# A change to a kernel

A Trainium2 kernel in raw Bass. Each change is traced through the code before it is run; then its result is given, and at the end why.

## The inputs

From the reference program:

~~~python
D_MODEL = 1024
BATCH = 1
SEQ = 512
DEPTH = 2
N_META = 16
MLA_HEADS = 8
Q_LORA = 384
KV_LORA = 256
QK_NOPE = 64
QK_ROPE = 32
V_HEAD = 64
ROPE_THETA = 10000.0
Q_BLOCK = 128
HG_HEADS = 4
HG_KDIM = 128
HG_VDIM = 128
HG_CHUNK = 64
D_FF = 2816
EPS = 1e-6
NEG_BIG = -1e30
F_MIN = 1e-20
MLA_WIDTH = MLA_HEADS * V_HEAD
HG_FWIDTH = HG_HEADS * HG_KDIM
HG_WIDTH = HG_HEADS * HG_VDIM
IN_SPLITS = (Q_LORA, KV_LORA, QK_ROPE, HG_FWIDTH, HG_FWIDTH, HG_WIDTH, HG_WIDTH, D_MODEL, D_MODEL)
D_IN = sum(IN_SPLITS)
DEPTH_2 = 1
SSM_WIDTH = D_MODEL // 2
SSM_GROUP = 16
SSM_GROUPS = SSM_WIDTH // SSM_GROUP
SSM_STATE = 64
N_HEADS = 8
HEAD_DIM = 64
ATTN_WIDTH = N_HEADS * HEAD_DIM
KV_DIM = HEAD_DIM
IDX_HEADS = 4
IDX_DIM = 64
INDEX_TOPK = 256
N_BRANCH = 2
D_FF_2 = -(-8 * D_MODEL // (3 * 256)) * 256
RMS_EPS = 1e-6
DT_MIN = 1e-3
DT_MAX = 1e-1
IN_SIZES = (SSM_WIDTH, ATTN_WIDTH, KV_DIM, KV_DIM, IDX_HEADS * IDX_DIM, IDX_DIM, IDX_HEADS, N_BRANCH * D_MODEL)
def setup_inputs(seed=0):
    out = dict(first_inputs(seed))
    for name, value in second_inputs(seed + 1).items():
        if name != "x":
            out[name + "_2"] = value
    return out
def setup_inputs(seed=0):
    import zlib
    import numpy as np
    out = dict(_drawn_inputs(seed))
    spreads = {}
    factors = {'ffn1_norm': 3.308,
     'mix_norm': 3.058,
     'q_norm': 8.0,
     'kv_norm': 8.0,
     'hg_lb_raw': 2.827,
     'hg_norm': 4.759,
     'ffn2_norm': 3.972,
     'norm1_g_2': 4.723,
     'A_re_2': 64.0,
     'A_im_2': 36.392,
     'log_dt_2': 36.976,
     'B_re_2': 51.296,
     'B_im_2': 51.168,
     'C_re_2': 51.352,
     'C_im_2': 51.816,
     'b_glu_2': 44.317,
     'q_norm_g_2': 8.0,
     'k_norm_g_2': 8.0,
     'idx_k_norm_g_2': 7.672,
     'norm2_g_2': 3.569}
    for name, (base, spread) in spreads.items():
        noise = np.random.default_rng([zlib.crc32(name.encode()), seed]).standard_normal(out[name].shape)
        drawn = base * np.exp(spread * noise) if base else spread * noise
        out[name] = __import__('jax').numpy.asarray(drawn.astype(out[name].dtype))
    for name, factor in factors.items():
        out[name] = (out[name] * factor).astype(out[name].dtype)
    return out
~~~

## The kernel

This version passes the check below. Parts that the changes do not touch are left out, as marked.

~~~python
from contextlib import ExitStack
import numpy as np
import concourse.bass as bass
from concourse import mybir
F32 = mybir.dt.float32
F32R = mybir.dt.float32r
I32 = mybir.dt.int32
ALU = mybir.AluOpType
ACT = mybir.ActivationFunctionType
AX = mybir.AxisListType.X
P = 128
D = 1024
KD = D // P
N_META, SEQ = 16, 512
T1 = N_META + SEQ
DEPTH = 2
EPS = 1e-6
HEADS = 8
# ... lines 19 to 22 left out
HG = 4
DFF = 2816
FT = DFF // P
SEGS = (8, 8, 6)
GRP, STATE, PCH = 32, 64, 16
CH = 8
NCH = SEQ // CH
# ... lines 30 to 36 left out
U_UKV = U_UQ + 6
U_HG = U_UKV + 8
# ... lines 39 to 57 left out
SPL, PAIRS = 4, 2
AHEAD = 3
TT1 = [(0, 16)] + [(16 + 128 * i, 128) for i in range(4)]
TT2 = [(128 * i, 128) for i in range(4)]
C_ID, C_CAUSAL, C_ROT, C_SWAP, C_BD, C_ONES = (128 * i for i in range(6))
# ... lines 63 to 67 left out
C_PH = C_KIDX + CH + 1
C_EPS = C_PH + 6
NCONST = C_EPS + 4
V_GAIN = 0
# ... lines 72 to 81 left out
    def __init__(self, eng, sem):
        self.eng, self.sem, self.base, self.count = eng, sem, 0, 0
# ... lines 84 to 87 left out
def build(nc, a, out):
    with ExitStack() as ctx:
# ... lines 90 to 97 left out
        xh = at("xh", [P, KD, T1], F32R)
        xl = at("xl", [P, KD, T1], F32R)
# ... lines 100 to 109 left out
        HF = at("HF", [P, HG, T1], F32, oa + 8 * T1 * 4)
# ... lines 111 to 113 left out
        rstd = at("rstd", [P, T1])
# ... lines 115 to 135 left out
        R = at("R", [P, 13120])
# ... lines 137 to 140 left out
        ident, causal, rotm, swap, bd64, ones = (cc(o) for o in (C_ID, C_CAUSAL, C_ROT, C_SWAP, C_BD, C_ONES))
        eps = con[:, C_EPS:C_EPS + 4]
        mask_i = con[:, C_MASK:C_MASK + 1024].bitcast(I32).rearrange("p (l t) -> p l t", l=8)
        pair = [ctx.enter_context(nc.psum_tensor(f"pair{i}", [P, 2, 512], F32)) for i in range(PAIRS)]
        aux45 = ctx.enter_context(nc.psum_tensor("aux45", [P, 2, 512], F32))
        aux67 = ctx.enter_context(nc.psum_tensor("aux67", [P, 2, 512], F32))
        bank = [aux45[:, 0, :], aux45[:, 1, :], aux67[:, 0, :], aux67[:, 1, :]]
# ... lines 148 to 150 left out
        S = {n: ctx.enter_context(nc.semaphore(n)) for n in ("apart s5v_in gate_sig gates_in split_hi split_done gemm_done evacuated norm_act x_ready ss_done rms_done rstd_ok "
                  "silu_done a_done ahi_done a_ready sig_done m_done mhi_done m_ready consts_in params_in "
                  "dve_step act_step cur_ok rot_done rope_ready rope_copied vt_done vt_copied "
                  "hg_act s5_pre kd_ready lv_done merged_lv kq_ready kht_done kht_copied ds_done s_ready o_done o_evac "
                  "hgsq hgss hgrms yb_in ybhi yo_ready oth "
                  "u_perm u_out u_in s5_par tab_ok wt_done wt_copied mk_done mk_copied toep_in x_done z_ok zs_done st_ok "
# ... lines 157 to 163 left out
        def U(l, k, i=0):
            return (B2 + k if l is None else l * LAYER + k) + i * 4
        def apart(eng):
            eng.sem_inc(S["apart"], 1)
        def halves(ap, th):
            return ap.rearrange("p (a t) -> p a t", a=2)
        def psum_pair(k, th):
            return pair[k % PAIRS][:, :, 0:th]
# ... lines 172 to 175 left out
        ROPED = (SQ, SQA, A32)
        HSQ, HRMS = (SQ, SQA), (GS, SG)
# ... lines 178 to 183 left out
        vtok = R[:, 8448:11008].rearrange("p (c v) -> p c v", c=5)
        oT = R[:, 11008:13120].rearrange("p (j t) -> p j t", j=4)
# ... lines 186 to 208 left out
        WW = [W, spare[:, 0:1024].rearrange("p (g k c) -> p g k c", g=8, k=CH)]
        EE = [E, R[:, 5120:6272].rearrange("p (g k c) -> p g k c", g=8, k=CH + 1)]
        bt = spare[:, 1024:2080]
        WT = R[:, 9344:10368].rearrange("p (g r) -> p g r", g=8)
        TO = R[:, 10368:11392].rearrange("p (g r) -> p g r", g=8)
        MK = R[0:PCH, 11392:12416].rearrange("p (g r) -> p g r", g=8)
# ... lines 215 to 224 left out
        relb = [ybuf, z_out]
        negq = [negr[:, 64 * i * (i + 1):64 * (i + 1) * (i + 2)] for i in range(4)]
        negm = [negt[:, 64 * i * (i + 1):64 * (i + 1) * (i + 2)] for i in range(4)]
# ... lines 228 to 260 stand in the diff
                return 0, 0, None
            return st - c0, st + sz - c0, causalr[:, :] if sz == P else causal[0:sz, 0:sz]
        def mask2(i, c0, c1):
# ... lines 264 to 266 left out
        def _(sp):
            def load(l, k, src, kt, i=0):
                sp.wait_ge(S["gemm_done"], U(l, k, i) + 1)
                apart(sp)
                sp.dma_start(raw[:, k % SPL, 0:kt * P].rearrange("p (k m) -> p k m", k=kt), src).then_inc(raw_loaded[k % SPL], 16)
            def cols(w, l, k0, kt, c0):
                if l is None:
                    v = w[k0 * P:(k0 + kt) * P, :].rearrange("(k p) m -> p k m", p=P)
# ... lines 275 to 321 left out
        def _(pool):
            pool.sem_inc(S["gemm_done"], SPL)
            pool.sem_inc(S["evacuated"], PAIRS)
# ... lines 325 to 354 left out
            def tables(b):
                for tab, na, nb, xr, xi, kn in ((WW[b % 2], 0, 1, Dr, Di, CH), (EE[b % 2], 2, 3, Cr, Ci, CH + 1)):
                    for g0, n in ((0, 8),) if kn == CH else ((0, 4), (4, 4)):
                        sh = [P, n, kn, PCH]
                        gs = slice(8 * b + g0, 8 * b + g0 + n)
                        part, t = tab[:, g0:g0 + n], bt[:, 0:n * kn * PCH].rearrange("p (g k c) -> p g k c", g=n, k=kn)
# ... lines 361 to 364 left out
                        add = nc.gpsimd.tensor_tensor(part, part, t, ALU.add)
# ... lines 366 to 380 left out
            for _ in first:
                pass
            for b in range(4):
# ... lines 384 to 389 left out
                for _ in tables(b + 1) if b < 3 else ():
                    pass
            run(None, U_GLU, [4] * 4, 1)
            run(None, U_PROJ2, [4] * 4, 4)
            run(None, U_WO2, [KD] * 4, 2)
# ... lines 395 to 406 stand in the diff
                        norm_sum(*sums)
                    for n, (w, x) in enumerate(((wh, xs[0]), (wh, xs[1]), (wl, xs[0]))):
                        for h in range(2):
# ... lines 410 to 416 stand in the diff
                for h in range(2):
                    mm = nc.tensor.matmul(pa[:, h, 0:T // 2], ones, tm(SQA)[:, h * (T // 2):(h + 1) * (T // 2)],
                                          start=True, stop=True)
                mm.then_inc(S["ss_done"], 1)
            def ffn(l, ub, fi, x0, T, nrm):
                th = T // 2
                k, f0 = ub, 0
                for g, nf in enumerate(SEGS):
                    peel = 0
                    if g == 0:
                        peel = 1
                        for j in range(4):
                            gemm(l, k + j, KD, (xh, xl), th,
                                 ready=(lambda kk: (S["x_ready"], x0 + kk + 1)) if j == 0 else None,
                                 sums=(nrm, T) if j == 0 else None)
                    with pe.Fori(0, nf // 2 - peel) as i:
                        for j in range(4):
                            gemm(l, k + 4 * peel + j, KD, (xh, xl), th, i)
                    k += 2 * nf
                    with pe.Fori(0, KD // 4) as i:
                        for j in range(4):
                            gemm(l, k + j, nf, (ah, al), th, i,
                                 ready=(lambda kk, f0=f0: (S["a_ready"], fi * FT + f0 + kk + 1)) if j == 0 else None)
                    k += KD
                    f0 += nf
            def proj(l, ub, y, th, yr):
                with pe.Fori(0, KD // 4) as i:
                    for j in range(4):
                        gemm(l, ub + j, 4, y, th, i, ready=(lambda kk: (S["yo_ready"], yr + kk + 1)) if j == 0 else None)
            def wo(l, ub, th, m0):
                with pe.Fori(0, KD // 4) as i:
# ... lines 448 to 454 stand in the diff
                    i, h = divmod(n, HEADS)
# ... lines 456 to 467 stand in the diff
                        if msk is not None:
                            mm = nc.tensor.matmul(b[0:sz, m0:m1], identr[:, :] if sz == P else ident[0:sz, 0:sz], msk, start=False, stop=True)
                    mm.then_inc(sm["s_done"], 1)
# ... lines 471 to 477 stand in the diff
                    i, h = divmod(n, HEADS)
# ... lines 479 to 498 stand in the diff
                        ks, kn = tt[x]
                        mm = nc.tensor.matmul(bank[3][0:sz, h * 64:h * 64 + 64], ptbuf[n % 2][0:kn, x, 0:sz], v_of(x, kn, h),
                                              start=(x == 0), stop=(x == i))
                    mm.then_inc(sm["pv_done"], 1)
                def turn_out(i):
                    st, sz = tt[i]
                    pe.wait_ge(sm["osb_ok"], base * len(tt) + i + 1)
                    round_free()
                    for j in range(4):
                        mm = nc.tensor.transpose(bank[2][:, j * 128:j * 128 + sz], osb[0:sz, j * 128:(j + 1) * 128], ident[0:sz, 0:sz])
                    mm.then_inc(sm["pt_done"], 1)
                scores(0)
                for n in range(A.n):
                    if n + 1 < A.n:
                        scores(n + 1)
# ... lines 514 to 519 stand in the diff
                        turn_out((n - 2) // HEADS)
                values(A.n - 1)
                turn_out(len(tt) - 1)
            def v_turns(src, base):
                for i, (st, sz) in enumerate(TT1):
                    r = base + i
                    if i >= 2:
                        pe.wait_ge(S["vt_copied"], r - 1)
                    for j in range(4):
                        mm = nc.tensor.transpose(bank[2 + i % 2][0:sz, j * 128:(j + 1) * 128], src(j, st, sz), ident)
                    mm.then_inc(S["vt_done"], 1)
            with pe.Fori(0, DEPTH) as l:
# ... lines 532 to 534 left out
                for j in range(KQ + KKV):
                    gemm(l, U_C + j, KD, (xh, xl), th, ready=(lambda kk: (S["x_ready"], xb + kk + 1)) if j == 0 else None,
                         sums=(xb + KD, T1) if j == 0 else None)
# ... lines 538 to 543 left out
                def rotate(u, pa=aux45, src=SG):
                    pe.wait_ge(S["evacuated"], U(l, u) + 1 + PAIRS)
                    for h in range(2):
                        mm = nc.tensor.matmul(pa[:, h, 0:th], rotm, tm(src)[:, h * th:(h + 1) * th], start=True, stop=True)
                    mm.then_inc(S["rot_done"], 1)
                rotate(U_C + 5)
                gemm(l, U_UQ + 4, KQ, (ah, al), th)
                gemm(l, U_UQ + 5, KQ, (ah, al), th)
                for j in range(8):
                    if j == 1:
                        rotate(U_UQ + 4, aux45, GS)
                    if j == 2:
                        rotate(U_UQ + 5, aux67)
                    gemm(l, U_UKV + j, KKV, (ah[:, KQ:KQ + KKV, :], al[:, KQ:KQ + KKV, :]), th,
# ... lines 558 to 572 stand in the diff
                    nl = sz.bit_length()
                    for m in range(nl):
                        if m or i == 0:
# ... lines 576 to 578 left out
                        for h in range(HG):
# ... lines 580 to 583 left out
                            mm = nc.tensor.matmul(bank[lv % 2][0:sz, h * 128:h * 128 + n], lt, rt, start=True, stop=True)
                        mm.then_inc(S["lv_done"], 1)
# ... lines 586 to 594 left out
                    for h in range(HG):
                        mm = nc.tensor.transpose(bank[3][0:sz, h * 128:(h + 1) * 128], kh[:, h, 0:sz], ident)
                    mm.then_inc(S["kht_done"], 1)
                    pe.wait_ge(S["merged_lv"], l * LEVELS + lv)
                    for h in range(HG):
                        mm = nc.tensor.matmul(bank[2][:, h * 128:h * 128 + sz], vtok2[0:sz, i, h * 128:(h + 1) * 128],
                                              attnT[0:sz, h, 0:sz], start=True, stop=(i == 0))
                        if i > 0:
                            mm = nc.tensor.matmul(bank[2][:, h * 128:h * 128 + sz], Sst[:, h, :], qt[:, h, 0:sz],
                                                  start=False, stop=True)
                    mm.then_inc(S["o_done"], 1)
                    pe.wait_ge(S["kht_copied"], l * 5 + i + 1)
                    for h in range(HG):
                        mm = nc.tensor.matmul(bank[3][:, h * 128:(h + 1) * 128], khT[0:sz, h, :],
                                              vtok2[0:sz, i, h * 128:(h + 1) * 128], start=True, stop=True)
                    mm.then_inc(S["ds_done"], 1)
                def hg_sum(h):
# ... lines 612 to 614 left out
                    for x in range(2):
                        mm = nc.tensor.matmul((aux45, aux67)[h % 2][:, x, 0:th], ones, tm(HSQ[h % 2])[:, x * th:(x + 1) * th],
# ... lines 617 to 621 left out
                for h in range(HG):
                    for x in range(2):
                        gemm(l, U_PROJ + 2 * h + x, 4, (ah[:, 0:4, :], al[:, 0:4, :]), th,
                             ready=(lambda kk: (S["yo_ready"], l * 8 + kk + 1)) if h == x == 0 else None)
# ... lines 626 to 723 left out
        def _(act):
# ... lines 725 to 732 left out
            def ahead(l, k, i=0, turns=1):
                kts = KT2 if l is None else KT1 + KT1[:AHEAD]
                if k + AHEAD < len(kts):
                    first = 0 if turns > 1 else 4 * i if isinstance(i, int) else 0
                    n = {kts[k + AHEAD + first + 4 * t] for t in range(turns)}
                    assert len(n) == 1
                    hi(l, k + AHEAD, i, P * n.pop())
# ... lines 740 to 775 left out
            def residual(l, ub, nrm, gain, T):
                for m in range(KD):
                    act.wait_ge(S["evacuated"], U(l, ub + m) + 1 + PAIRS)
# ... lines 779 to 781 left out
            def store(l, ub, nrm, gain, T):
                for m in range(KD):
                    ahead(l, ub + m)
                    act.wait_ge(S["evacuated"], U(l, ub + m) + 1 + PAIRS)
                    act.dma_start(out[m * P:(m + 1) * P, :], hT[:, m, N_META:T1]).then_inc(S["stored"], 16)
            def gate(l, ub, g, T, sets):
                act.wait_ge(S["evacuated"], U(l, ub + g) + 1 + PAIRS)
                nc.scalar.activation(gst[:, g % 2, 0:T], gst[:, g % 2, 0:T], ACT.Sigmoid).then_inc(S["gate_sig"], 1)
                act.wait_ge(S["gate_sig"], sets * (2 * KD) + g + 1)
                act.dma_start(gscr[g, :, 0:T], gst[:, g % 2, 0:T]).then_inc(gate_stored[g % 2], 16)
                ahead(l, ub + g)
            def gates_back(l, ub, T, dst, sets):
                for x in range(2):
                    act.wait_ge(gate_stored[x], sets * (KD * 16) + KD * 16)
                act.wait_ge(S["gemm_done"], U(l, ub + 2 * KD) + SPL)
                act.dma_start(dst, gscr[:, :, 0:T].rearrange("m p t -> p m t")).then_inc(S["gates_in"], 16)
            def merged(l, ub, T, m0):
                for m in range(KD):
                    act.wait_ge(S["m_done"], m0 + m + 1)
                    nc.scalar.activation(mh[:, m, 0:T], tm(MB[m % 2], T), ACT.Copy).then_inc(S["mhi_done"], 1)
                    ahead(l, ub + m)
            def v_copies(dst, base):
                for i, (st, sz) in enumerate(TT1):
                    act.wait_ge(S["vt_done"], base + i + 1)
                    nc.scalar.activation(dst[0:sz, i, :], bank[2 + i % 2][0:sz, :], ACT.Copy).then_inc(S["vt_copied"], 1)
            def attention(A, base, between=None):
                tt, sm = A.tt, A.sem
                for n in range(A.n):
                    i, h = divmod(n, HEADS)
                    st, sz = tt[i]
# ... lines 812 to 822 stand in the diff
                        between(n)
            act.wait_ge(S["params_in"], 16)
            for m in range(KD):
# ... lines 826 to 828 left out
                prep(hT[:, m, :], vec[:, V_GAIN + m:V_GAIN + m + 1], xh[:, m, :], T1, SQ2[m % 2])
# ... lines 830 to 836 left out
            with act.Fori(0, DEPTH) as l:
# ... lines 838 to 840 left out
                for j in range(KQ + KKV):
                    act.wait_ge(S["evacuated"], U(l, U_C + j) + 1 + PAIRS)
                    prep(ckr[:, j, :], pcur[:, j:j + 1], ah[:, j, :], T1)
                    ahead(l, U_C + j)
                rms(nb + 1, T1, QLORA, rstd_q, aux45, 1, QK ** -0.5)
                rms(nb + 2, T1, KVLORA, rstd_kv, aux67)
                for j in range(1 + 6 + 8):
                    ahead(l, U_C + 5 + j)
                    if j == 6:
                        act.wait_ge(S["rope_ready"], 3 * l + 1)
                        nc.scalar.activation(kT[64:96, :, :], tm(ROPED[0])[64:96, :].unsqueeze(1).broadcast_to([ROPE, HEADS, T1]),
                                             ACT.Copy).then_inc(S["rope_copied"], 1)
                    if j in (9, 10):
                        act.wait_ge(S["rope_ready"], 3 * l + j - 7)
                        for x in range(4):
                            ins = nc.scalar.activation(qT[64:96, 4 * (j - 9) + x, :], tm(ROPED[j - 8])[32 * x:32 * x + 32, :], ACT.Copy)
# ... lines 857 to 864 stand in the diff
                            for j in range(4):
                                nc.scalar.activation(x[:, j, :], x[:, j, :], ACT.Silu).then_inc(S["hg_act"], 1)
                    if n == HG_SIG:
                        act.wait_ge(S["evacuated"], U(l, U_HG + 12) + PAIRS)
                        for j in range(4):
                            nc.scalar.activation(HK[:, j, :], HF[:, j, :], ACT.Sigmoid, scale=-1.0)
                            nc.scalar.activation(HF[:, j, :], HF[:, j, :], ACT.Sigmoid).then_inc(S["hg_act"], 1)
                attention(at1, l, hg_inputs)
                v_copies(vtok2, l * 10 + 5)
                lv = g = 0
                for i, (st, sz) in enumerate(TT1):
# ... lines 876 to 886 left out
                    nc.scalar.activation(HQ[:, :, st:st + sz], bank[2].rearrange("p (h t) -> p h t", h=HG)[:, :, 0:sz],
                                         ACT.Copy, scale=128 ** -0.5).then_inc(S["o_evac"], 1)
                def hg_square(h):
                    nc.scalar.activation(tm(HSQ[h % 2]), HQ[:, h, :], ACT.Square).then_inc(S["hgsq"], 1)
                def hg_rms(h):
                    act.wait_ge(S["hgss"], l * HG + h + 1)
                    nc.scalar.activation(halves(tm(HRMS[h % 2]), T1), (aux45, aux67)[h % 2][:, :, 0:T1 // 2], ACT.Sqrt,
                                         scale=1.0 / 128, bias=eps[:, 0:1]).then_inc(S["hgrms"], 1)
# ... lines 895 to 898 left out
                for j in range(4):
                    nc.scalar.activation(ah[:, j, :], oT[:, j, :], ACT.Copy).then_inc(S["oth"], 1)
# ... lines 901 to 916 left out
            for m in range(KD):
                if m >= 2:
                    act.wait_ge(S["x_ready"], X2 + m - 1)
                nc.scalar.activation(tm(SQ2[m % 2], SEQ), hT[:, m, N_META:T1], ACT.Square,
                                     scale=vec[:, V_GAIN + 48 + m:V_GAIN + 49 + m]).then_inc(S["norm_act"], 1)
# ... lines 922 to 978 left out
            def rows_of_chunk(b):
                act.wait_ge(S["wt_done"], b + 1)
                for x in range(2):
                    ins = nc.scalar.activation(WT[:, 4 * x:4 * x + 4, :], bank[x].rearrange("p (g r) -> p g r", g=4), ACT.Copy)
# ... lines 983 to 988 left out
            for b in range(4):
                act.wait_ge(S["s5_pre"], 4 + b)
                nc.scalar.activation(tmp[:, 0:512], tmp[:, 0:512], ACT.Sin, scale=-1.0, bias=con[:, C_PH + 5:C_PH + 6])
                nc.scalar.activation(tmp[:, 512:1024], tmp[:, 512:1024], ACT.Sin,
                                     scale=con[:, C_PH + 4:C_PH + 5]).then_inc(S["act_step"], 1)
# ... lines 994 to 1008 left out
            def s5_out(n):
                if n < 4:
                    y_out(3, 2 * n, 2 * n + 2)
                if n == 4:
                    for x in range(2):
                        act.wait_ge(gate_stored[x], (DEPTH * KD + KD) * 16)
                    act.wait_ge(S["gemm_done"], U(None, U_GLU) + SPL)
# ... lines 1016 to 1027 left out
                if 0 <= j < 4:
                    act.wait_ge(S["evacuated"], U(None, U_GLU + j) + 1 + PAIRS)
                    nc.scalar.activation(glu[j % 3], glu[j % 3], ACT.Sigmoid, bias=vec[:, V_BG + j:V_BG + j + 1]).then_inc(S["gl_sig"], 1)
                    ahead(None, U_GLU + j)
                j = n - GLU_AT - 4
                if 0 <= j < 4:
                    act.wait_ge(S["gl_in"], 4 + j + 1)
                    nc.scalar.activation(ah[:, 4 + j, 0:SEQ], glu[j % 3], ACT.Copy).then_inc(S["gl_hi"], 1)
# ... lines 1036 to 1042 stand in the diff
            residual(None, U_WO2, n2 + 1, lambda m: vec[:, V_GAIN + 64 + m:V_GAIN + 65 + m], SEQ)
            ffn(None, U_F3, 2 * DEPTH, SEQ, None, None, store)
            act.wait_ge(S["stored"], 16 * KD)
        @block.vector
# ... lines 1047 to 1055 stand in the diff
                    v.tensor_copy(tm(SQA, T), tm(sq, T))
                else:
                    v.tensor_tensor(tm(SQA, T), tm(SQA, T), tm(sq, T), ALU.add)
                return v.scalar_tensor_tensor(lo, src, gain, hi.bitcast(F32), ALU.mult, ALU.subtract).then_inc(S["x_ready"], 1)
            def inv_rms(n, T, dst):
                dve.wait_ge(S["rms_done"], n + 1)
                v.reciprocal(dst[:, 0:T], dst[:, 0:T]).then_inc(S["rstd_ok"], 1)
                dve.wait_ge(S["rstd_ok"], n + 1)
            def add_residual(l, k, m, factor, T, i=0):
                dve.wait_ge(S["gemm_done"], U(l, k, i) + 1 + SPL)
                hm = hT[:, m, T1 - T:T1] if isinstance(m, int) else hT[:, bass.ds(m, 1), T1 - T:T1].rearrange("p o t -> p (o t)")
                v.scalar_tensor_tensor(halves(hm, T // 2), psum_pair(k, T // 2), factor, halves(hm, T // 2),
                                       ALU.mult, ALU.add).then_inc(S["evacuated"], 1)
# ... lines 1069 to 1073 left out
            def ffn(l, ub, fi, T, factor, last):
                k, f0, th = ub, 0, T // 2
                apart(dve)
                for g, nf in enumerate(SEGS):
                    with dve.Fori(0, nf // 2) as i:
                        for j in range(2):
# ... lines 1080 to 1083 left out
                            dve.wait_ge(S["evacuated"], U(l, k + 2 * j + 1, i) + 1 + PAIRS)
# ... lines 1085 to 1098 left out
            def gate(l, ub, g, T, sets, scale):
                if g >= 2:
                    dve.wait_ge(gate_stored[g % 2], sets * (KD * 16) + g // 2 * 16)
                evac(l, ub + g, gst[:, g % 2, 0:T], scale, T // 2)
            def gated(l, k, m, gates, T):
                evac(l, k, gates[:, m, :], gates[:, m, :], T // 2)
            def merged(l, ub, gates, T, m0):
# ... lines 1106 to 1108 left out
                for m in range(KD):
# ... lines 1110 to 1112 left out
                    evac(l, ub + m, buf, gates[:, KD + m, :], T // 2)
                    dve.wait_ge(S["evacuated"], U(l, ub + m) + 1 + PAIRS)
                    v.tensor_tensor(buf, buf, gates[:, m, :], ALU.add).then_inc(S["m_done"], 1)
# ... lines 1116 to 1151 stand in the diff
                    step(v.reciprocal(rinv[0:sz, i % 2, :], rsum[0:sz, i % 2, :]))
                    v.tensor_tensor(osb[0:sz, :].rearrange("p (h d) -> p h d", h=HEADS),
                                    bank[3][0:sz, :].rearrange("p (h d) -> p h d", h=HEADS),
                                    rinv[0:sz, i % 2, :].unsqueeze(2).broadcast_to([sz, HEADS, 64]), ALU.mult).then_inc(sm["osb_ok"], 1)
                def copy_out(i):
                    st, sz = tt[i]
                    ctr["r"] += 1
                    dve.wait_ge(sm["pt_done"], rbase + ctr["r"])
                    v.tensor_copy(out_to[:, :, st:st + sz], bank[2].rearrange("p (j t) -> p j t", j=4)[:, :, 0:sz]).then_inc(sm["pt_copied"], 1)
                    dve.wait_ge(sm["pt_copied"], rbase + ctr["r"])
                row_max(0)
# ... lines 1163 to 1168 stand in the diff
                    if n >= 1 and (n - 1) % HEADS == HEADS - 1:
                        normalise((n - 1) // HEADS)
                    if n >= 2 and (n - 2) % HEADS == HEADS - 1:
                        copy_out((n - 2) // HEADS)
                normalise(len(tt) - 1)
                copy_out(len(tt) - 1)
            dve.wait_ge(S["params_in"], 16)
            for m in range(KD):
                if m >= 1:
                    dve.wait_ge(S["x_ready"], m)
                prep(m, hT[:, m, :], vec[:, V_GAIN + m:V_GAIN + m + 1], xh[:, m, :], xl[:, m, :], T1, m == 0, SQ2[m % 2])
# ... lines 1180 to 1202 left out
            with dve.Fori(0, DEPTH) as l:
# ... lines 1204 to 1227 left out
                for j in range(4):
                    dve.wait_ge(S["gemm_done"], U(l, U_UQ + j) + 1 + SPL)
                    v.tensor_tensor(halves(qT[0:64, 2 * j, :], th), psum_pair(U_UQ + j, th)[0:64], halves(rstd_q[0:64, :], th), ALU.mult)
                    v.tensor_tensor(halves(qT[0:64, 2 * j + 1, :], th), psum_pair(U_UQ + j, th)[64:128], halves(rstd_q[64:128, :], th),
                                    ALU.mult).then_inc(S["evacuated"], 1)
                rope(0)
                evac(l, U_UQ + 4, tm(GS), rstd_q, th)
                evac(l, U_UQ + 5, tm(SG), rstd_q, th)
                for j in range(4):
                    dve.wait_ge(S["gemm_done"], U(l, U_UKV + j) + 1 + SPL)
                    v.tensor_tensor(halves(kT[0:64, 2 * j, :], th), psum_pair(U_UKV + j, th)[0:64], halves(rstd_kv[0:64, :], th), ALU.mult)
                    v.tensor_tensor(halves(kT[0:64, 2 * j + 1, :], th), psum_pair(U_UKV + j, th)[64:128], halves(rstd_kv[64:128, :], th),
                                    ALU.mult).then_inc(S["evacuated"], 1)
                    if j == 0:
                        rope(1, aux45, GS)
                    if j == 1:
                        rope(2, aux67)
                dve.wait_ge(S["rope_copied"], 3 * l + 3)
                apart(dve)
# ... lines 1247 to 1262 stand in the diff
                lv = 0
                for i, (st, sz) in enumerate(TT1):
                    nl = sz.bit_length()
                    def blk(x, m, st=st, sz=sz):
                        return x[:, :, st:st + sz].rearrange("p h (b m) -> p h b m", m=m)
                    def merge(m, n, sz=sz):
# ... lines 1269 to 1272 left out
                        dst = attnT[0:sz, :, 0:sz]
                        msk = mask_i[0:sz, m:m + 1, 0:sz]
                        src = bank[n % 2][0:sz, :].rearrange("p (h t) -> p h t", h=HG)
                        if m == 0:
                            v.copy_predicated(dst, msk.broadcast_to([sz, HG, sz]), src[:, :, 0:sz]).then_inc(S["merged_lv"], 1)
                        else:
                            hm = 1 << (m - 1)
                            nb_ = sz // (2 * hm)
                            v.copy_predicated(dst.rearrange("p h (b m) -> p h b m", m=2 * hm)[:, :, :, hm:],
                                              msk.rearrange("p o (b m) -> p o b m", m=2 * hm)[:, :, :, hm:].broadcast_to([sz, HG, nb_, hm]),
                                              src[:, :, 0:sz // 2].rearrange("p h (b m) -> p h b m", m=hm)).then_inc(S["merged_lv"], 1)
# ... lines 1284 to 1317 left out
                    else:
                        for h in range(HG):
                            ins = v.scalar_tensor_tensor(Sst[:, h, :], Sst[:, h, :], HF[:, h, st + sz - 1:st + sz], ds[:, h, :], ALU.mult, ALU.add)
# ... lines 1321 to 1546 left out
                    v.tensor_copy(halves(glu[j % 3], th), psum_pair(U_GLU + j, th)).then_inc(S["evacuated"], 1)
# ... lines 1548 to 1566 left out
GAINS = ("ffn1_norm", "mix_norm", "ffn2_norm")
# ... lines 1568 to 1615 left out
    parts = [cols(n[k][l]) for l in range(DEPTH) for k in GAINS] + [cols(n["final_norm"]), cols(n["norm1_g_2"][0]), cols(n["norm2_g_2"][0])]
# ... lines 1617 to 1639 left out
~~~

## The check

Each version is built for the chip and then run in the instruction-level simulator with its race detector on. The run must end, and the outputs must be finite and agree with the reference within bounds. A version can fail by a data race, a semaphore race, a deadlock, NaN or inf, wrong values, a read of memory that it has not written, or a refusal by the build. The simulator fills memory that was never written with NaN and refuses most reads of bytes that still belong to an earlier tile.

## Change 1, to the kernel above

~~~diff
--- before.py
+++ after.py
@@ -228,33 +228,42 @@
         gates1 = gat[:, :].rearrange("p (m t) -> p m t", t=T1)
         gates2 = gat[:, 0:2 * KD * SEQ].rearrange("p (m t) -> p m t", t=SEQ)
         hgv = [gst[:, 0, :], gst[:, 1, :], negt[:, 0:T1], negt[:, T1:2 * T1]]
-        HG_SILU, HG_SIG, HG_F = 23, 33, 35
+        HG_SILU, HG_SIG, HG_F = 23, 32, 34
+        HG_WHOLE = (0, 24, 33)
         EARLY = 8
         SKIP_AT, GLU_AT, PROJ_AT = 9, 15, 23
-        def hg_units(n):
-            return range(n * 16 // at1.n, (n + 1) * 16 // at1.n)
+        def hg_slices(n):
+            if n >= 39:
+                return 0, 0
+            x = ((1, 2), (1, 2), (1, 1))[n % 3]
+            return (KD, x[0] + x[1]) if n in HG_WHOLE else x
+        def hg_done(n, slot):
+            before = sum(sum(hg_slices(x)) for x in range(n))
+            return (before + sum(hg_slices(n)[:slot + 1])) // KD
+        def hg_ends(n, slot):
+            return range(hg_done(n, 0) if slot else hg_done(n - 1, 1) if n else 0, hg_done(n, slot))
         pbuf = [tmp[:, i * T1:(i + 1) * T1] for i in range(2)]
         ptbuf = [tmp[:, 2 * T1 + i * 640:2 * T1 + (i + 1) * 640].rearrange("p (c t) -> p c t", c=5) for i in range(2)]
         osb = tmp[:, 2336:2848]
         class Attn:
-            def __init__(self, tt, name):
+            def __init__(self, tt, name, sets):
                 self.tt, self.n = tt, len(tt) * HEADS
+                self.sets = sets
                 self.sem = {}
                 for s in "s_done max_done p_done pt_done pt_copied pv_done osb_ok".split():
                     self.sem[s] = ctx.enter_context(nc.semaphore(f"{name}_{s}"))
-                self.rounds = []
-                self.last = {}
+                self.chunks = []
                 for step in range(self.n):
                     i = step // HEADS
-                    ch = [c for c in range(i + 1) if tt[c][1] == 128]
-                    small = [c for c in range(i + 1) if tt[c][1] < 128]
-                    rr = [ch + small] if len(ch + small) <= 4 else [ch, small]
-                    for r in rr:
-                        self.rounds.append((step, r))
-                    self.last[step] = len(self.rounds)
-        at1, at2 = Attn(TT1, "mla"), Attn(TT2, "dsa")
+                    self.chunks.append([c for c in range(i + 1) if tt[c][1] == 128] + [c for c in range(i + 1) if tt[c][1] < 128])
+            def score(self, n):
+                return self.sets[n % 2]
+            def turned(self, n, x, rows, sz):
+                return bank[2][0:rows, x * 128:x * 128 + sz] if x < 4 else self.score(n)[0:rows, 1, 384:384 + sz]
+        at1 = Attn(TT1, "mla", (aux45, pair[1]))
+        at2 = Attn(TT2, "dsa", (aux45[:, 0:1, :], aux45[:, 1:2, :]))
         def rounds_until(A, n):
-            return A.last[n] + sum(1 for i in range(len(A.tt)) if HEADS * i + HEADS + 1 < n)
+            return n + 1 + sum(1 for i in range(len(A.tt)) if HEADS * i + HEADS + 1 < n)
         def mask1(i, c0, c1):
             st, sz = TT1[i]
             if c1 <= st:
@@ -395,12 +404,14 @@
             ffn(None, U_F3)
         @block.tensor
         def _(pe):
-            def gemm(l, k, kt, xs, th, i=0, ready=None, t0=0, sums=None):
-                pe.wait_ge(S["split_done"], U(l, k, i) + 1)
-                pe.wait_ge(S["evacuated"], U(l, k, i) + 1)
+            def gemm(l, k, kt, xs, th, i=0, ready=None, t0=0, sums=None, part=None, alone=False):
+                part = range(kt) if part is None else part
+                if part[0] == 0:
+                    pe.wait_ge(S["split_done"], U(l, k, i) + 1)
+                    pe.wait_ge(S["evacuated"], U(l, k, i) + (PAIRS if alone else 1))
                 s = k % SPL
-                pp = pair[k % PAIRS]
-                for kk in range(kt):
+                pp = pair[0 if alone else k % PAIRS]
+                for kk in part:
                     if ready is not None:
                         pe.wait_ge(*ready(kk))
                     if sums is not None and kk == kt - 1:
@@ -410,7 +421,8 @@
                             mm = nc.tensor.matmul(pp[:, h, 0:th], w[:, s, kk * P:(kk + 1) * P],
                                                   x[:, kk, t0 + h * th:t0 + (h + 1) * th],
                                                   start=(kk == 0 and n == 0), stop=(kk == kt - 1 and n == 2))
-                mm.then_inc(S["gemm_done"], 1)
+                if part[-1] == kt - 1:
+                    mm.then_inc(S["gemm_done"], 1)
             def norm_sum(t, T, pa=aux45):
                 pe.wait_ge(S["consts_in"], 16)
                 pe.wait_ge(S["x_ready"], t)
@@ -448,7 +460,7 @@
                     for j in range(4):
                         gemm(l, ub + j, KD, (mh, ml), th, i,
                              ready=(lambda kk: (S["m_ready"], m0 + kk + 1)) if j == 0 else None)
-            def attention(A, base, lhs_q, rhs_k, v_of, mask_of, between=None):
+            def attention(A, base, lhs_q, rhs_k, v_of, mask_of, between=None, after=None):
                 tt, sm = A.tt, A.sem
                 ctr = {"r": 0}
                 def scores(n):
@@ -456,12 +468,12 @@
                     st, sz = tt[i]
                     K = st + sz
                     wide = K > 512
-                    back = 1 if wide or (n >= 1 and tt[(n - 1) // HEADS][0] + 128 > 512) else 2
-                    if n >= back:
-                        pe.wait_ge(sm["p_done"], base * A.n + n - back + 1)
+                    if n >= 2:
+                        pe.wait_ge(sm["p_done"], base * A.n + n - 1)
                     if h == 0 and A is at2:
                         pe.wait_ge(S["negm_ok"], i + 1)
-                    parts = [(bank[n % 2], 0, K)] if not wide else [(bank[0], 0, K // 2), (bank[1], K // 2, K)]
+                    to = A.score(n)
+                    parts = [(to[:, 0, :], 0, K)] if not wide else [(to[:, 0, :], 0, K // 2), (to[:, 1, :], K // 2, K)]
                     for b, c0, c1 in parts:
                         mm = nc.tensor.matmul(b[0:sz, 0:c1 - c0], lhs_q(h, st, sz), rhs_k(h, c0, c1), start=True, stop=mask_of(i, c0, c1)[2] is None)
                         m0, m1, msk = mask_of(i, c0, c1)
@@ -471,7 +483,7 @@
                 def round_free():
                     r = ctr["r"]
                     if r:
-                        pe.wait_ge(sm["pt_copied"], base * (len(A.rounds) + len(tt)) + r)
+                        pe.wait_ge(sm["pt_copied"], base * (A.n + len(tt)) + r)
                         apart(pe)
                     ctr["r"] += 1
                 def turn(n):
@@ -479,20 +491,17 @@
                     st, sz = tt[i]
                     pe.wait_ge(sm["p_done"], base * A.n + n + 1)
                     apart(pe)
-                    for step, chunks in A.rounds:
-                        if step != n:
-                            continue
-                        round_free()
-                        for x, c in enumerate(chunks):
-                            ks, kn = tt[c]
-                            mm = nc.tensor.transpose(bank[2][0:kn, x * 128:x * 128 + sz], pbuf[n % 2][0:sz, ks:ks + kn], ident[0:sz, 0:sz])
-                        mm.then_inc(sm["pt_done"], 1)
+                    round_free()
+                    for x, c in enumerate(A.chunks[n]):
+                        ks, kn = tt[c]
+                        mm = nc.tensor.transpose(A.turned(n, x, kn, sz), pbuf[n % 2][0:sz, ks:ks + kn], ident[0:sz, 0:sz])
+                    mm.then_inc(sm["pt_done"], 1)
                 def values(n):
                     i, h = divmod(n, HEADS)
                     st, sz = tt[i]
                     if h == 0 and (i > 0):
                         pe.wait_ge(sm["osb_ok"], base * len(tt) + i)
-                    pe.wait_ge(sm["pt_copied"], base * (len(A.rounds) + len(tt)) + rounds_until(A, n))
+                    pe.wait_ge(sm["pt_copied"], base * (A.n + len(tt)) + rounds_until(A, n))
                     if i == 0:
                         apart(pe)
                     for x in range(i + 1):
@@ -514,6 +523,8 @@
                     if between is not None:
                         between(n)
                     turn(n)
+                    if after is not None:
+                        after(n)
                     if n >= 1:
                         values(n - 1)
                     if n >= 2 and (n - 2) % HEADS == HEADS - 1:
@@ -558,15 +569,20 @@
                          ready=(lambda kk: (S["x_ready"], xb + KD + KQ + kk + 1)) if j == 0 else None)
                 pe.wait_ge(S["evacuated"], U(l, U_HG) + PAIRS)
                 v_turns(lambda j, st, sz: vT[:, j, st:st + sz], l * 10)
-                def hg_inputs(n):
-                    for q in hg_units(n):
-                        gemm(l, U_HG + q, KD, (xh, xl), th)
+                hg_at = [0]
+                def hg_slice(n, slot):
+                    for _ in range(hg_slices(n)[slot]):
+                        q, kk = divmod(hg_at[0], KD)
+                        gemm(l, U_HG + q, KD, (xh, xl), th, part=(kk,), alone=True)
+                        hg_at[0] += 1
                 pe.wait_ge(S["rope_copied"], 3 * l + 3)
                 pe.wait_ge(S["vt_copied"], l * 10 + 5)
                 attention(at1, l, lambda h, st, sz: qT[:, h, st:st + sz], lambda h, c0, c1: kT[:, h, c0:c1],
-                          lambda x, kn, h: vtok[0:kn, x, h * 64:h * 64 + 64], mask1, hg_inputs)
+                          lambda x, kn, h: vtok[0:kn, x, h * 64:h * 64 + 64], mask1,
+                          lambda n: hg_slice(n, 0), lambda n: hg_slice(n, 1))
+                assert hg_at[0] == 16 * KD
                 pe.wait_ge(S["evacuated"], U(l, U_GATE) + PAIRS)
-                pe.wait_ge(at1.sem["pt_copied"], (l + 1) * (len(at1.rounds) + len(TT1)))
+                pe.wait_ge(at1.sem["pt_copied"], (l + 1) * (at1.n + len(TT1)))
                 v_turns(lambda j, st, sz: hgv[j][:, st:st + sz], l * 10 + 5)
                 lv = 0
                 for i, (st, sz) in enumerate(TT1):
@@ -812,11 +828,11 @@
                     K = st + sz
                     act.wait_ge(sm["max_done"], base * A.n + n + 1)
                     if n >= 2:
-                        act.wait_ge(sm["pt_done"], base * (len(A.rounds) + len(tt)) + rounds_until(A, n - 2))
+                        act.wait_ge(sm["pt_done"], base * (A.n + len(tt)) + rounds_until(A, n - 2))
                     if K > 512:
-                        src, dst = aux45[0:sz, :, 0:K // 2], pbuf[n % 2][0:sz, 0:K].rearrange("p (a t) -> p a t", a=2)
+                        src, dst = A.score(n)[0:sz, :, 0:K // 2], pbuf[n % 2][0:sz, 0:K].rearrange("p (a t) -> p a t", a=2)
                     else:
-                        src, dst = bank[n % 2][0:sz, 0:K], pbuf[n % 2][0:sz, 0:K]
+                        src, dst = A.score(n)[0:sz, 0, 0:K], pbuf[n % 2][0:sz, 0:K]
                     nc.scalar.activation(dst, src, ACT.Exp, bias=nmx[0:sz, n:n + 1],
                                          accum_out=rsum[0:sz, i % 2, h:h + 1]).then_inc(sm["p_done"], 1)
                     if between is not None:
@@ -857,8 +873,9 @@
                         ins.then_inc(S["rope_copied"], 1)
                 v_copies(vtok, l * 10)
                 def hg_inputs(n):
-                    for q in hg_units(n):
-                        ahead(l, U_HG + q)
+                    for slot in range(2):
+                        for q in hg_ends(n, slot):
+                            ahead(l, U_HG + q)
                     if n == HG_SILU:
                         act.wait_ge(S["evacuated"], U(l, U_HG + 8) + PAIRS)
                         for x in (HQ, HGT):
@@ -1036,7 +1053,7 @@
                 if PROJ_AT + 1 <= n < PROJ_AT + 1 + KD:
                     ahead(None, U_PROJ2 + n - PROJ_AT - 1)
             attention(at2, 0, s5_out)
-            act.wait_ge(at2.sem["pt_copied"], len(at2.rounds) + len(TT2))
+            act.wait_ge(at2.sem["pt_copied"], at2.n + len(TT2))
             for j in range(4):
                 nc.scalar.activation(ah[:, j, 0:SEQ], oT[:, j, 0:SEQ], ACT.Copy).then_inc(S["oth"], 1)
             merged(None, U_PROJ2 + KD, SEQ, DEPTH * KD)
@@ -1047,9 +1064,9 @@
         def _(dve):
             step = Seq(dve, S["dve_step"])
             v = nc.vector
-            def evac(l, k, dst, scale, th, i=0):
+            def evac(l, k, dst, scale, th, i=0, alone=False):
                 dve.wait_ge(S["gemm_done"], U(l, k, i) + 1 + SPL)
-                v.tensor_tensor(halves(dst, th), psum_pair(k, th), halves(scale, th), ALU.mult).then_inc(S["evacuated"], 1)
+                v.tensor_tensor(halves(dst, th), psum_pair(0 if alone else k, th), halves(scale, th), ALU.mult).then_inc(S["evacuated"], 1)
             def prep(t, src, gain, hi, lo, T, first, sq=SQ):
                 dve.wait_ge(S["norm_act"], t + 1)
                 if first:
@@ -1116,36 +1133,33 @@
                     if m >= 1:
                         lo(m - 1)
                 lo(KD - 1)
-            def attention(A, base, out_to, between=None):
+            def attention(A, base, out_to, between=None, before=None):
                 tt, sm = A.tt, A.sem
-                rbase = base * (len(A.rounds) + len(tt))
+                rbase = base * (A.n + len(tt))
                 ctr = {"r": 0}
                 def row_max(n):
                     i, h = divmod(n, HEADS)
                     st, sz = tt[i]
                     K = st + sz
                     dve.wait_ge(sm["s_done"], base * A.n + n + 1)
-                    src = aux45[0:sz, :, 0:K // 2] if K > 512 else bank[n % 2][0:sz, 0:K]
+                    src = A.score(n)[0:sz, :, 0:K // 2] if K > 512 else A.score(n)[0:sz, 0, 0:K]
                     v.tensor_reduce(nmx[0:sz, n:n + 1], src, mybir.AxisListType.XY if K > 512 else AX, ALU.max, negate=True).then_inc(sm["max_done"], 1)
                 def copies(n):
                     i, h = divmod(n, HEADS)
                     st, sz = tt[i]
-                    for stp, chunks in A.rounds:
-                        if stp != n:
-                            continue
-                        ctr["r"] += 1
-                        dve.wait_ge(sm["pt_done"], rbase + ctr["r"])
-                        if n >= 2:
-                            dve.wait_ge(sm["pv_done"], base * A.n + n - 1)
-                        full = [c for c in chunks if tt[c][1] == 128]
-                        if full:
-                            ins = v.tensor_copy(ptbuf[n % 2][:, full[0]:full[-1] + 1, 0:sz],
-                                                bank[2].rearrange("p (c t) -> p c t", c=4)[:, 0:len(full), 0:sz])
-                        if len(full) < len(chunks):
-                            kn = tt[chunks[-1]][1]
-                            x = len(chunks) - 1
-                            ins = v.tensor_copy(ptbuf[n % 2][0:kn, chunks[-1], 0:sz], bank[2][0:kn, x * 128:x * 128 + sz])
-                        ins.then_inc(sm["pt_copied"], 1)
+                    chunks = A.chunks[n]
+                    ctr["r"] += 1
+                    dve.wait_ge(sm["pt_done"], rbase + ctr["r"])
+                    if n >= 2:
+                        dve.wait_ge(sm["pv_done"], base * A.n + n - 1)
+                    full = [c for c in chunks if tt[c][1] == 128]
+                    if full:
+                        ins = v.tensor_copy(ptbuf[n % 2][:, full[0]:full[-1] + 1, 0:sz],
+                                            bank[2].rearrange("p (c t) -> p c t", c=4)[:, 0:len(full), 0:sz])
+                    if len(full) < len(chunks):
+                        kn = tt[chunks[-1]][1]
+                        ins = v.tensor_copy(ptbuf[n % 2][0:kn, chunks[-1], 0:sz], A.turned(n, len(chunks) - 1, kn, sz))
+                    ins.then_inc(sm["pt_copied"], 1)
                 def normalise(i):
                     st, sz = tt[i]
                     dve.wait_ge(sm["pv_done"], base * A.n + (i + 1) * HEADS)
@@ -1163,6 +1177,8 @@
                 for n in range(A.n):
                     if n + 1 < A.n:
                         row_max(n + 1)
+                    if before is not None:
+                        before(n)
                     copies(n)
                     if between is not None:
                         between(n)
@@ -1247,16 +1263,18 @@
                 for j in range(4):
                     evac(l, U_UKV + 4 + j, vT[:, j, :], rstd_kv, th)
                 hg_dst = [x[:, j, :] for x in (HQ, HGT, HF) for j in range(4)] + hgv
+                def hg_evac(n, slot):
+                    for q in hg_ends(n, slot):
+                        evac(l, U_HG + q, hg_dst[q], rstd[:, :], th, alone=True)
                 def hg_inputs(n):
-                    for q in hg_units(n):
-                        evac(l, U_HG + q, hg_dst[q], rstd[:, :], th)
+                    hg_evac(n, 1)
                     if HG_F <= n < HG_F + 4:
                         j = n - HG_F
                         dve.wait_ge(S["hg_act"], l * 12 + 8 + j + 1)
                         step(v.tensor_scalar(HF[:, j, :], HF[:, j, :], pcur[:, 9 + j:10 + j], pcur[:, 5 + j:6 + j], ALU.mult, ALU.add))
                         v.tensor_scalar(HF[:, j, :], HF[:, j, :], 1e-20, None, ALU.max)
                         step(v.tensor_scalar(HK[:, j, :], HK[:, j, :], pcur[:, 9 + j:10 + j], None, ALU.mult))
-                attention(at1, l, oT, hg_inputs)
+                attention(at1, l, oT, hg_inputs, lambda n: hg_evac(n, 0))
                 def due(lv):
                     if lv >= 3 and lv % 2 == 1 and lv // 2 - 1 < 2 * KD:
                         gate(l, U_GATE, lv // 2 - 1, T1, l, rstd[:, :])
~~~

### Trace

**Step 1. Hunks in order.**
- Constants: HG_SIG becomes 32 and HG_F 34. `hg_slices`, `hg_done` and `hg_ends` replace `hg_units`. `Attn` gains `sets` and `chunks`, and rounds become one per step. at1 scores use aux45 for even n and pair[1] for odd n; at2 uses the two halves of aux45. `turned` puts the fifth chunk in order (x=4) at `self.score(n)[0:rows, 1, 384:384 + sz]`.
- PE `gemm`: gains `part` and `alone` (always pair[0], waiting on evacuated at U+PAIRS).
- PE attention: `scores` always waits two steps back; `turn` uses one round; `after(n)` is added between `turn` and `values`.
- PE caller: HG units run in slices of one kk.
- ACT: Exp reads `A.score(n)`, `pt_done` counts change, and `ahead` follows `hg_ends`.
- DVE: `evac` gains `alone`; `row_max` and `copies` use the new places; `before(n)` evacuates slot 0.

**Step 2. Slice count.** Do the slices sum to 16 units of KD=8? For n=0..38 the base sums are 3, 3, 2, so 13·8 = 104. The three whole entries add 24. The total is 128 = 16·8, so the assert `hg_at[0] == 16 * KD` holds. Before n=24 the count is 64+8 = 72, a unit boundary; before n=33 it is 88+16 = 104, also a boundary. The whole slots therefore start at kk=0.

**Step 3. Can PE and DVE wait on each other over the single pair[0]?** Each new unit waits for every earlier unit to be evacuated.
- n=0: slot 0 runs unit 0, then `turn(0)`, then after(0) starts unit 1 and waits for the evacuation of unit 0. DVE does that in `before(0)`, after row_max(1), whose scores(1) PE has already issued.
- A unit ending inside after(n): DVE evacuates after `copies(n)`. That needs turn(n), issued before after(n), and pv_done of step n-2, issued in loop n-1.
- n=33: unit 13 is whole in slot 0, and unit 14 starts in after(33), served by `before(33)`.

No cycle appears in the printed lines. The body of ACT's `hi` is left out.

**Step 4. Gate-function timing.** At n=23 ACT waits for units 0..7, that is 64 slices. The count after n=20 is 56+8 = 64. At n=32 it waits for units 0..11, or 96 slices; the count after n=30 is 83+16 = 99. HG_F = 34 reads after hg_act, which ACT issues at n=32. These steps are served.

**Step 5. pair[1] at entry and exit.** Before attention PE waits `S["evacuated"], U(l, U_HG) + PAIRS`, so both pairs are drained before scores(1). Afterwards PE waits for every evacuation up to U_GATE and for all of `at1.n + len(TT1)` copies, so later GEMMs into pair[1] find its readers finished.

**Step 6. Accumulation split over slices.** Does another matmul with start between slices disturb pair[0]? Scores go to aux45 and pair[1], turns to bank[2] or the score set, values to bank[3]. The Trainium skill's PSUM page states that a first matmul clears bits only in its own 2 KiB bank. No intervening write is in pair[0], so its sums stay intact.

**Step 7. Round numbers.** turn_out(0..2) follow in loops 9, 17 and 25, and turn_out(3) in loop 33. Therefore turn(31) is round 32+3 = 35, and turn(32) is round 36. `rounds_until(A, 31)` is 32 plus the three i with 8i+9 < 31, giving 35. This agrees.

**Step 8. The fifth transposed chunk.** It occurs for i=4, n=32..39, with chunks [1,2,3,4,0]. Chunk 0 has kn=16 and x=4, so turn(32) writes `aux45[0:16, 1, 384:512]`. Wide scores use columns 0:264 of each half, so the columns are disjoint, but bank 1 of aux45 is shared. The write itself comes after `p_done` of step 32, hence after row_max(32) and Exp(32) have read.

When is that bank reused? scores(34) takes set 34%2 = 0, aux45, and its second part writes `to[:, 1, :]`, the same bank, rows 0:128 and so the same quadrant. Does it wait for DVE's `v.tensor_copy(ptbuf[n % 2][0:kn, chunks[-1], 0:sz], A.turned(...))` of step 32?

**Step 9. Waits on PE up to scores(34), with base 0.**
- turn(32): round_free has r=35 and waits pt_copied ≥ 35, which covers turn(31).
- after(32): the count before n=32 is 102. Slot 0 takes slice 102 and slot 1 takes slice 103, which is kk=7 of unit 12. With `part[0]` nonzero there is no wait at all.
- values(31): waits pt_copied ≥ 35.
- Loop 32's turn_out test is (30)%8 = 6, so none runs.
- Loop 33 begins with scores(34): `pe.wait_ge(sm["p_done"], base * A.n + n - 1)`, that is 33, which is Exp(32). That Exp precedes turn(32), so it says nothing about the copy.

The wait for pt_copied ≥ 36 first occurs in turn(33)'s round_free, after scores(34). Unit 13's evacuation wait is in between(33), also after it.

**Step 10. Could DVE's own order close it?** DVE runs row_max(33), before(32), the full copy of bank[2], then the small copy from aux45 bank 1, and only then increments pt_copied to 36. PE has received nothing from DVE after that point; max_done 33 comes before the copies. So PE may write aux45 bank 1 while DVE still reads it. The Trainium skill's PSUM page says a TensorE write and a VectorE access to one bank × quadrant collide even at disjoint columns, with no arbitration. The suspicion stands.

The same pattern recurs at scores(35) against turned(33) in pair[1] where nothing longer intervenes: in loop 33, after turn(33), values(32) waits on `pt_copied` only for round 36, but turn_out(3) then has round_free wait for r=37, which covers turn(33). That one is closed. For scores(36) against turned(34), loop 34 has no turn_out, so only values(33) waits, and it covers turn(33) alone. It is open unless a unit starts in after(34): the count before 34 is 104+11 = 115; slot 0 takes slice 115 and slot 1 takes 116 and 117, all inside unit 14, so there is no wait. It is open too.

**Step 11. at2.** K is at most 512 and there are at most four chunks, so `turned` stays in bank[2], and round_free guards that bank. The halves of aux45 alternate, with p_done two steps back.

**Step 12. Weighing.** Slice counts, evacuations and entry waits close. The uncovered reuse is the score set's second bank, where chunk 0's transpose lies until DVE copies it, while scores two steps later wait only for Exp. Nothing orders the two on any schedule. The forecast is a data race in the form of a PSUM bank conflict, first at scores(34). The remaining doubt is whether disjoint columns in one bank are reported.

Verdict before the run: it fails with a data race (chance of passing: 13 in 100).

### Result

The version failed with a data race.

~~~text
PsumBankConflict: PSUM bank conflict (core 0): DVE READ(aux45) and the earlier PE WRITE(aux45) both use PSUM bank 5, partitions 0-31, and nothing orders them: the earlier instruction is PE instruction #4568 and engine DVE is only synchronized with PE instructions through #4555.
Prior Instruction I-6828 :  PE Matmult out=[dt.float32@aux45_set+648:[[1024, 128], [1, 128]]] in=[dt.float32r@causalr_80_set:[[128, 128], [1, 128]], dt.float32r@identr_79_set:[[128, 128], [1, 128]]] start_tensor_calc=False stop_tensor_calc=True tile_size=(128, 128) tile_position=(0, 0)  update:S[mla_s_done]++1
Current Instruction I-18959 : DVE TensorCopy out=[dt.float32@tmp_63_set+1056:[[3168, 16], [1, 128]]] in=[dt.float32@aux45_set+896:[[1024, 16], [1, 128]]]  update:S[mla_pt_copied]++1
  Fil
~~~

## Trying a fix

Steps 8 to 10 found this fault. The message, cut after "Fil", names its two ends: the PE mask matmul at aux45+648, column 136 of half 1, and the DVE copy at aux45+896, column 384, both in bank 5, partitions 0-31. `scores` lacks a `pt_copied` wait.

~~~diff
--- before.py
+++ after.py
@@ -471,4 +471,6 @@
                     if n >= 2:
                         pe.wait_ge(sm["p_done"], base * A.n + n - 1)
+                        if len(A.chunks[n - 2]) > 4:
+                            pe.wait_ge(sm["pt_copied"], base * (A.n + len(tt)) + rounds_until(A, n - 2))
                     if h == 0 and A is at2:
                         pe.wait_ge(S["negm_ok"], i + 1)
~~~

`scores(34)` now waits for round 36, `scores(35)` for 37 and `scores(36)` for 39, each the copy of the step two back in the same set. That copy needs only turns and values that PE issued earlier, so no cycle appears. The count includes `turn_out(3)` at 38. The remaining risk is a hidden second fault, such as the earlier `HG_SIG` against buffers whose layout is left out. Chance of passing: 84 in 100.

The patched version passed the check.

The run confirms that the new wait closes the reported conflict and that no second fault shows in the simulator; the patched version was not run on a chip. The patch cures the fault. It gives up an overlap: from `scores(34)` on, PE no longer writes scores while DVE copies the step two back. At `scores(35)` the wait adds no order, since `turn_out(3)` already waited for round 37. No other place needs mending.

## Why change 1 failed

The deciding rule comes from the Trainium skill's PSUM page and the message: two engines on one bank and quadrant conflict, disjoint columns included. By that page a chip is harmed too where the two accesses meet in time: an error status and mostly wrong reads. Before the change chunk 0 had its own round in bank[2], and `round_free` made the next write there wait for its copy.

The trace in hindsight. The forecast was right. Steps 8 to 10 decided it, and the recounts there hold. The result settles the doubt of step 12: disjoint columns of one bank are reported. Step 3 rested partly on the left-out body of `hi`. The second open place named in step 10, `scores(36)` after `turn(34)`, is closed in the patched version by the same new wait, at 39.

To carry over. When a change parks a second product in an unused corner of a double-buffered PSUM bank, check that the bank's next TensorE write in the same 32-partition quadrant is ordered after that product's reader, not only after the reader of the first; disjoint columns do not help.
